# A change to a kernel

A Trainium2 kernel in raw Bass. Each change is traced through the code before it is run; then its result is given, and at the end why.

## The inputs

From the reference program:

~~~python
D_MODEL = 1024
BATCH = 1
SEQ = 512
DEPTH = 2
GRID_W = 64
CTX_LEN = 256
EPS = 1e-6
F32 = jnp.float32
N_EVEN = (DEPTH + 1) // 2
N_ODD = DEPTH // 2
DA_HEADS = 4
DA_QK_DIM = 64
DA_V_DIM = 2 * DA_QK_DIM
DA_SCALE = DA_QK_DIM ** -0.5
DA_QBLOCK = 128
ROPE_THETA = 10000.0
ROPE_PAIRS = DA_QK_DIM // 4
DA_QW = DA_HEADS * 2 * DA_QK_DIM
DA_VW = DA_HEADS * DA_V_DIM
DA_IN = 2 * DA_QW + DA_VW
GDN_HEADS = 4
GDN_DK = 128
GDN_DV = 128
GDN_CONV = 4
GDN_CHUNK = 64
GDN_W = GDN_HEADS * GDN_DK
GDN_VW = GDN_HEADS * GDN_DV
GDN_IN = 2 * GDN_W + 2 * GDN_VW + 4 * GDN_HEADS
L0_IN = DA_IN + GDN_IN
MIX0_OUT = DA_VW + GDN_VW
LRU_WIDTH = D_MODEL
LRU_BLOCKS = 8
LRU_BW = LRU_WIDTH // LRU_BLOCKS
LRU_CONV = 4
LRU_C = 8.0
FFN_HIDDEN = int(math.ceil(8 * D_MODEL / 3 / 256)) * 256
kernel_name = "hybrid_diffattn_gdn_rglru_prefix_dit"
~~~

The reference program's inputs, by name, type and shape:

~~~text
x: float32 [1, 512, 1024]
c: float32 [1, 1024]
ctx: float32 [1, 256, 1024]
c_ctx: float32 [1024]
ev_norm1: float32 [1, 1024]
ev_norm2: float32 [1, 1024]
ev_ada_w: float32 [1, 1024, 6144]
ev_ada_b: float32 [1, 6144]
ev_w_in: float32 [1, 1024, 3600]
ev_w_out: float32 [1, 1024, 1024]
ev_q_norm: float32 [1, 64]
ev_k_norm: float32 [1, 64]
ev_lam_q1: float32 [1, 64]
ev_lam_k1: float32 [1, 64]
ev_lam_q2: float32 [1, 64]
ev_lam_k2: float32 [1, 64]
ev_sub_norm: float32 [1, 128]
ev_gdn_conv: float32 [1, 4, 1536]
ev_gdn_a_log: float32 [1, 2, 4]
ev_gdn_dt_bias: float32 [1, 2, 4]
ev_gdn_o_norm: float32 [1, 128]
ev_ffn_w_gu: float32 [1, 1024, 5632]
ev_ffn_w_down: float32 [1, 2816, 1024]
od_norm1: float32 [1, 1024]
od_norm2: float32 [1, 1024]
od_ada_w: float32 [1, 1024, 6144]
od_ada_b: float32 [1, 6144]
od_w_in: float32 [1, 1024, 2048]
od_conv_w: float32 [1, 4, 1024]
od_conv_b: float32 [1, 1024]
od_w_r: float32 [1, 2, 8, 128, 128]
od_b_r: float32 [1, 2, 1024]
od_w_i: float32 [1, 2, 8, 128, 128]
od_b_i: float32 [1, 2, 1024]
od_lam: float32 [1, 2, 1024]
od_w_out: float32 [1, 1024, 1024]
od_ffn_w_gu: float32 [1, 1024, 5632]
od_ffn_w_down: float32 [1, 2816, 1024]
~~~

## The kernel

This version passes the check below. Parts that the changes do not touch are left out, as marked.

~~~python
import concourse.bass as bass
from concourse import mybir
import numpy as np
P = 128
D = 1024
KD = D // P
CT, LT = 256, 512
T = CT + LT
TC = T // 2
NTT = T // P
NCT = CT // P
CP, LP, TP = 2, 2 + CT + 2, 774
PADDED = TP - 4
F = 2816
KH = F // 2 // P
H = 4
EPS = 1e-6
LAMBDA_INIT = 0.2
GRID_W = 64
NU0 = 28
SCOLS = 16
def shape_constants():
# ... lines 23 to 44 left out
class Gemm:
    def __init__(self, name, n, k, kind, segs, after, flush=False):
        self.name, self.n, self.k, self.kind, self.segs, self.flush = name, n, k, kind, segs, flush
        self.act_out = {"both": n, "dve": 0, "act": n, "turns": n // 2}[kind]
        self.dve_out = {"both": n, "dve": n, "act": 0, "turns": n // 2}[kind]
        self.pend = None if after is None or after.flush else after.last_group
        self.last_group = segs[-1][2]
        self.ub = after.ub + after.n if after else 0
        self.ea = after.ea + after.act_out if after else 6
        self.ed = after.ed + after.dve_out if after else 6
def build(nc, A, out, stop=99, dump=None):
    f32, f32r = mybir.dt.float32, mybir.dt.float32r
    ALU, ACT, AX = mybir.AluOpType, mybir.ActivationFunctionType, mybir.AxisListType
    ds = bass.ds
    BASE = (nc.sbuf_base + 31) // 32 * 32
    place = [BASE]
    def at(off, name, shape, dt=f32):
        return nc.alloc_sbuf_tensor_at(name, [P] + list(shape), dt, offset=off)
    def region(nbytes):
        off = place[0]
        place[0] += (nbytes + 31) // 32 * 32
        return off
    R_X = region(4 * KD * T)
    R_Y = region(8 * KD * T)
    R_U = region(4 * NU0 * TP)
    R_W = region(4 * 2 * KH * P)
    R_S = region(8 * 2 * KH * P)
    R_A = region(4 * 2 * KD * P)
    X = at(R_X, "X", [KD, T])
    YH = at(R_Y, "YH", [KD, T], f32r)
    YL = at(R_Y + 4 * KD * T, "YL", [KD, T], f32r)
    U = at(R_U, "U", [NU0, TP])
    WRAW = at(R_W, "WRAW", [2, KH * P])
    WHI = at(R_S, "WHI", [2, KH * P], f32r)
    WLO = at(R_S + 4 * 2 * KH * P, "WLO", [2, KH * P], f32r)
    ARAW = at(R_A, "ARAW", [2, D])
    def small(name, shape, dt=f32):
        n = 4
        for s in shape:
            n *= s
        return at(region(n), name, shape, dt)
    CST = small("CST", [3, P])
    IDENT, ONES, HEADS = CST[:, 0, :], CST[:, 1, :], CST[:, 2, :]
    VT = small("VT", [3, P])
    SC = small("SC", [2 * KD])
    MOD = [small(f"MOD{l}", [48, 2]) for l in range(2)]
    AN = small("AN", [2, KD, 2])
    R_C = region(8 * D)
    ACC = at(R_C, "ACC", [2, D])
    EPSC = small("EPSC", [1])
    RS = at(R_U + 79872, "RS", [T])
    SQA = at(R_U + 82944, "SQA", [T])
    WSR = at(R_U + 82944, "WSR", [KD, SCOLS])
    WSH = at(R_U + 83456, "WSH", [KD, SCOLS], f32r)
    WSL = at(R_U + 83968, "WSL", [KD, SCOLS], f32r)
    SG = small("SG", [NTT, SCOLS])
    assert place[0] <= 229368, place[0]
    XTOK = at(R_U, "XTOK", [NTT, D])
    VR = at(R_U + 4 * NTT * D, "VR", [3, P])
    CR = at(R_U + 4 * NTT * D + 4 * 3 * P, "CR", [P])
    AFIRST = [at(R_Y, "AFIRST0", [6, 2 * D]), at(R_U + 28672, "AFIRST1", [2, 2 * D])]
    SQ = at(R_U + 67584, "SQ", [2, T])
    TMP = at(R_U + 67584 + 8 * T, "TMP", [2, T])
    VK = at(R_Y, "VK", [NTT, H * P])
    PR = at(R_Y + 12288, "PR", [2, 2, T])
    WT = at(R_Y + 24576, "WT", [2, T])
    ROPE = at(R_Y + 30720, "ROPE", [2, LT])
    HSQ = at(R_Y + 34816, "HSQ", [2, PADDED])
    HRS = at(R_Y + 40992, "HRS", [2, PADDED])
    GN = at(R_C, "GN", [16])
    AST = at(R_C + 64, "AST", [24, 8])
    LAM = at(R_C + 832, "LAM", [8])
    OA = at(R_U + 4 * 8 * TP, "OA", [H, T])
    CV = at(R_Y, "CV", [2, PADDED])
    KTOK = at(R_U, "KTOK", [NTT, H, P])
    VTOK = at(R_U + 12288, "VTOK", [NTT, H, P])
    OG = at(R_U + 4 * 20 * TP, "OG", [H, T])
# ... lines 122 to 125 left out
    TRI = at(R_Y + 40960, "TRI", [16, P])
    small_at = [R_C + 1024]
    def gdn_small(name):
        small_at[0] += 192
        return at(small_at[0] - 192, name, [6, 8])
    BETA, GX, GE, GZ, GZ2, GP, GG, GC, GL, EG, EGL, DEC, BEG = [gdn_small(n) for n in (
        "BETA", "GX", "GE", "GZ", "GZ2", "GP", "GG", "GC", "GL", "EG", "EGL", "DEC", "BEG")]
    ALDT = at(R_C + 1024 + 13 * 192, "ALDT", [2, 8])
    EAL = at(R_C + 1024 + 13 * 192 + 64, "EAL", [8])
    OSQ = at(R_U, "OSQ", [2, T])
    ORS = at(R_U + 8 * T, "ORS", [2, T])
    OT = at(R_U + 16 * T, "OT", [2, T])
    OGAIN = at(R_C + 4096, "OGAIN", [2])
    HH = at(R_U, "HH", [KH, T], f32r)
    HL = at(R_U + 4 * KH * T, "HL", [KH, T], f32r)
    SILU = at(R_U + 67584, "SILU", [T])
    HF = at(R_U + 67584 + 4 * T, "HF", [T])
    UG = at(R_U, "UG", [KD, LT])
    XR = at(R_U + 16384, "XR", [KD, TP])
    XC = at(R_U + 41152, "XC", [KD, TP])
    WG = at(R_U + 65920, "WG", [2, 2, KD, P])
    LB = [[at(off + 6176 * b, f"L{n}{b}", [2, PADDED]) for b, n in enumerate("RIA")]
          for off in (R_Y, R_Y + 18528, R_U + 16384)]
    LH = [at(R_Y + 37056, "LH0", [2, PADDED]), at(R_U + 16384 + 18528, "LH1", [2, PADDED])]
    LS = [at(R_C + 64 * b, f"LS{b}", [16]) for b in range(7)]
    OUTT = at(R_U, "OUTT", [LT // P, D])
    G = [nc.alloc_psum_tensor(f"G{s}", [P, 2, 512], f32) for s in range(2)]
    N = nc.alloc_psum_tensor("N", [P, 2, 512], f32)
    MA = nc.alloc_psum_tensor("MA", [P, 2, 512], f32)
    M, ADA = MA[:, 0, :], MA[:, 1, :]
    BANKS = [G[0][:, 0, :], G[0][:, 1, :], G[1][:, 0, :], G[1][:, 1, :]]
    WIN0 = Gemm("win0", NU0, KD, "both", [(0, 4, 2), (4, 8, 3), (8, 12, 4), (12, 14, None)], None)
# ... lines 158 to 169 left out
    GEMMS = [WIN0, WOUT0, GU0A, DN0A, GU0B, DN0B, WIN1X, WIN1G, WOUT1, GU1A, DN1A, GU1B, DN1B]
    sem = nc.alloc_semaphore
    cst_in, vec_in, x_in, ws_in = sem("cst_in"), sem("vec_in"), sem("x_in"), sem("ws_in")
    vr_zero, small_set = sem("vr_zero"), sem("small_set")
    vec_t, vt_set, sc_set = sem("vec_t"), sem("vt_set"), sem("sc_set")
    x_t = sem("x_t")
    raw_full = [sem("raw_full0"), sem("raw_full1")]
    hi_split, lo_split, mm_done = sem("hi_split"), sem("lo_split"), sem("mm_done")
    evac_act, evac_dve = sem("evac_act"), sem("evac_dve")
    ada_full = [sem("ada_full0"), sem("ada_full1")]
    ada_first = [sem(f"ada_first{b}") for b in range(4)]
    c_in, c_t, sqa_set = sem("c_in"), sem("c_t"), sem("sqa_set")
    ada_used, ada_red, mod_set, gain_set = sem("ada_used"), sem("ada_red"), sem("mod_set"), sem("gain_set")
    sq_done, sq_mm, rs_done, tmp_done, yh_done, yl_done = (
        sem("sq_done"), sem("sq_mm"), sem("rs_done"), sem("tmp_done"), sem("yh_done"), sem("yl_done"))
    ws_split, sg_mm, sg_set = sem("ws_split"), sem("sg_mm"), sem("sg_set")
    dump_in = sem("dump_in")
    rope_in, mask_in, ald_in = sem("rope_in"), sem("mask_in"), sem("ald_in")
    gn_set, lam_prod, lam_mm, lam_exp, lam_set = sem("gn_set"), sem("lam_prod"), sem("lam_mm"), sem("lam_exp"), sem("lam_set")
    hsq_done, hsq_mm, hln_done, hrs_done, hn_done = sem("hsq_done"), sem("hsq_mm"), sem("hln_done"), sem("hrs_done"), sem("hn_done")
    rope_sw, rope_cos, rope_done = sem("rope_sw"), sem("rope_cos"), sem("rope_done")
# ... lines 191 to 235 left out
    NVEC = len(rows) + len(halves)
    V0, V1, V2 = VT[:, 0, :], VT[:, 1, :], VT[:, 2, :]
    def wtile(w, k0, kn, col, n=P):
        return w[k0 * P:(k0 + kn) * P, :].rearrange("(k p) c -> p k c", p=P)[:, :, ds(col, n)]
    def sp_unit(sp, g, i, s, src):
        if not (isinstance(i, int) and g.ub + 2 * i + s < 2):
            sp.wait_ge(lo_split, g.ub + 2 * i + s - 1)
        sp.dma_start(WRAW[:, s, 0:g.k * P].rearrange("p (k c) -> p k c", c=P), src).then_inc(raw_full[s], 16)
    def act_hi(act, g, i, s):
        act.wait_ge(raw_full[s], 16 * (g.ub // 2 + i + 1))
        if not (isinstance(i, int) and g.ub + 2 * i + s < 2):
            act.wait_ge(mm_done, g.ub + 2 * i + s - 1)
        nc.scalar.activation(WHI[:, s, 0:g.k * P], WRAW[:, s, 0:g.k * P], ACT.Copy).then_inc(hi_split, 1)
    def act_stream(act, g, out, started=False, then=None):
        if not started:
            for s in range(2):
# ... lines 252 to 257 left out
        for s in range(2):
            if then:
                act_hi(act, then, 0, s)
            if out:
                out(g.n // 2 - 1, s)
    def sp_stream(sp, g, src, started=False):
        for i0, i1, gi in g.segs:
            def pair(i):
                for s in range(2):
                    if not (started and isinstance(i, int) and i == 0):
                        sp_unit(sp, g, i, s, src(i, s))
                    if gi is not None:
                        sp_ada(sp, gi, i - i0, s)
            first = i0
            if i0 == 0 or gi == 2:
                pair(i0)
                first = i0 + 1
            with sp.Fori(first, i1) as i:
                pair(i)
    def pe_stream(pe, g, chunks, hi, lo, ready):
        def product(i, s):
            return pe_products(s, g.k, chunks, hi, lo, ready if isinstance(i, int) and i == 0 and s == 0 else None)
        pe.wait_ge(evac_act, g.ea)
        pe.wait_ge(evac_dve, g.ed)
        def unit(i, s):
            pe.wait_ge(lo_split, g.ub + 2 * i + s + 1)
            if not (isinstance(i, int) and i == 0):
                if g.kind in ("both", "act"):
                    pe.wait_ge(evac_act, g.ea + 2 * i + s - 1)
                if g.kind in ("both", "dve"):
                    pe.wait_ge(evac_dve, g.ed + 2 * i + s - 1)
                if g.kind == "turns":
                    pe.wait_ge(evac_dve if s else evac_act, (g.ed if s else g.ea) + i)
            product(i, s).then_inc(mm_done, 1)
        pend = g.pend
        for i0, i1, gi in g.segs:
            unit(i0, 0)
            if pend is not None:
                pe_ada_sum(pe, pend)
            unit(i0, 1)
            with pe.Fori(i0 + 1, i1) as i:
                for s in range(2):
                    unit(i, s)
            pend = gi
        if g.flush and pend is not None:
            pe_ada_sum(pe, pend)
    def dve_stream(dve, g, out):
        pend = g.pend
        for i0, i1, gi in g.segs:
            for s in range(2):
                out(i0, s)
                if gi is not None:
                    dve_ada(dve, gi, 0, s)
                if pend is not None:
                    dve_mod(dve, pend)
                    pend = None
            with dve.Fori(i0 + 1, i1) as i:
                for s in range(2):
                    out(i, s)
                    if gi is not None:
                        dve_ada(dve, gi, i - i0, s)
            pend = gi
        if g.flush and pend is not None:
            dve_mod(dve, pend)
    def pool_lo(pool, g, norm=None):
        def low(i, s):
            pool.wait_ge(hi_split, g.ub + 2 * i + s + 1)
            nc.gpsimd.tensor_tensor(WLO[:, s, 0:g.k * P], WRAW[:, s, 0:g.k * P],
                                    WHI[:, s, 0:g.k * P].bitcast(f32), ALU.subtract).then_inc(lo_split, 1)
        def add(i, s):
            t0 = segs(norm)[0][0]
            u = 2 * i + s
            pool.wait_ge(sq_done, KD * norm + u + 1)
            pool.wait_ge(sqa_set, (KD + 1) * (norm - 1) + u + 1)
            nc.gpsimd.tensor_tensor(SQA[:, t0:T], SQA[:, t0:T], SQ[:, s, t0:T], ALU.add).then_inc(sqa_set, 1)
        if norm is None:
            with pool.Fori(0, g.n // 2) as i:
# ... lines 335 to 343 left out
        if norm == 3:
            pool.wait_ge(ug_set, KD)
        nc.gpsimd.memset(SQA[:], 0.0).then_inc(sqa_set, 1)
        with pool.Fori(1, g.n // 2) as i:
            for s in range(2):
# ... lines 349 to 352 left out
    def act_squares(act, g, norm):
        t0 = segs(norm)[0][0]
        def out(i, s):
            u = 2 * i + s
            act.wait_ge(evac_dve, g.ed + u + 1)
            act.wait_ge(sqa_set, (KD + 1) * (norm - 1) + u)
            nc.scalar.activation(SQ[:, s:s + 1, t0:T], X[:, ds(u, 1), t0:T], ACT.Square).then_inc(sq_done, 1)
        return out
    def pe_products(s, kn, chunks, hi, lo, ready=None):
        for k in range(kn):
            if ready:
                ready(k)
            wh, wl = WHI[:, s, k * P:(k + 1) * P], WLO[:, s, k * P:(k + 1) * P]
            for c, (t0, n) in enumerate(chunks):
                o = G[s][:, c, 0:n]
                nc.tensor.matmul(o, wl, hi[:, k, t0:t0 + n], start=k == 0, stop=False)
                nc.tensor.matmul(o, wh, lo[:, k, t0:t0 + n], start=False, stop=False)
                last = nc.tensor.matmul(o, wh, hi[:, k, t0:t0 + n], start=False, stop=k == kn - 1)
        return last
    PADS = [(0, CP), (CP + CT, LP), (LP + LT, TP)]
    pads_set = sem("pads_set")
    BOTH = [(0, TC), (TC, TC)]
    def slab(gi, k):
        w = A["ev_ada_w" if gi < 6 else "od_ada_w"][0]
        return w.rearrange("(k p) c -> p k c", p=P)[:, ds(k, 1), D * (gi % 6):D * (gi % 6 + 1)]
    def first_slab(k):
        return AFIRST[0][:, k, :] if k < 6 else AFIRST[1][:, k - 6, :]
    def sp_ada(sp, gi, j, s):
        r = 8 * (gi - 2) + 2 * j + s
        if not (isinstance(j, int) and r < 2):
            sp.wait_ge(ada_used, r - 1)
        sp.dma_start(ARAW[:, s:s + 1, :], slab(gi, 2 * j + s)).then_inc(ada_full[s], 16)
    def dve_ada(dve, gi, j, s):
        dve.wait_ge(ada_full[s], 16 * (4 * (gi - 2) + j + 1))
        if isinstance(j, int) and j == 0 and s == 0:
            dve.wait_ge(ada_red, gi)
        else:
            dve.wait_ge(ada_used, 8 * (gi - 2) + 2 * j + s)
        for c in range(2):
            if isinstance(j, int) and j == 0 and s == 0:
                last = nc.vector.tensor_scalar(ACC[:, c, :], ARAW[:, s, :], SC[:, c:c + 1], None, ALU.mult)
            else:
                last = nc.vector.scalar_tensor_tensor(ACC[:, c:c + 1, :], ARAW[:, s:s + 1, :], SC[:, ds(2 * (2 * j + s) + c, 1)],
                                                      ACC[:, c:c + 1, :], ALU.mult, ALU.add)
        last.then_inc(ada_used, 1)
    def pe_ada_sum(pe, gi):
        pe.wait_ge(ada_used, 8 * (gi - 1))
        for f in range(KD):
            for c in range(2):
                o = ADA[:, 16 * gi + 2 * f + c:16 * gi + 2 * f + c + 1]
                last = nc.tensor.matmul(o, ACC[:, c, f * P:(f + 1) * P], ONES[:, 0:1], start=True, stop=True)
        last.then_inc(ada_red, 1)
    def dve_mod(dve, gi):
        dve.wait_ge(ada_red, max(gi + 1, 2))
        l, v = gi // 6, gi % 6
        return nc.vector.tensor_tensor(
            MOD[l][:, 8 * v:8 * v + 8, :], ADA[:, 16 * gi:16 * gi + 16].rearrange("p (u c) -> p u c", c=2),
            V0[:, 32 + 48 * l + 8 * v:40 + 48 * l + 8 * v].unsqueeze(2).broadcast_to([P, KD, 2]), ALU.add).then_inc(mod_set, 1)
    def segs(n):
        return [(CT, T, 0)] if n == 3 else [(0, CT, 1), (CT, T, 0)]
    def nchunks(n):
        return [(CT, LT)] if n == 3 else BOTH
    def act_norm(act, n, between=None):
        t0 = segs(n)[0][0]
        chunks = nchunks(n)
# ... lines 418 to 424 left out
        for c, (a, m) in enumerate(chunks):
            nc.scalar.activation(RS[:, a:a + m], N[:, c, 0:m], ACT.Ln, bias=EPSC[:, 0:1], scale=1.0 / D).then_inc(rs_done, 1)
        act.wait_ge(rs_done, 3 * n + len(chunks))
        nc.scalar.activation(RS[:, t0:T], RS[:, t0:T], ACT.Exp, scale=-0.5).then_inc(rs_done, 1)
        if between:
            between()
# ... lines 431 to 436 left out
    def pe_norm_first(pe, k):
        pe.wait_ge(sq_done, k + 1)
        for c, (a, m) in enumerate(BOTH):
            last = nc.tensor.matmul(N[:, c, 0:m], ONES, SQ[:, k % 2, a:a + m], start=k == 0, stop=k == KD - 1)
        last.then_inc(sq_mm, 1)
    def pe_norm(pe, n):
        pe.wait_ge(sqa_set, (KD + 1) * n)
        for c, (a, m) in enumerate(nchunks(n)):
            last = nc.tensor.matmul(N[:, c, 0:m], ONES, SQA[:, a:a + m], start=True, stop=True)
        last.then_inc(sq_mm, 1)
    def ready_norm(pe, n):
        return lambda k: pe.wait_ge(yl_done, KD * n + k + 1)
    def dve_norm(dve, n):
        dve.wait_ge(rs_done, 3 * n + len(nchunks(n)) + 1)
        def scaled(k):
            if k >= 2:
                dve.wait_ge(yl_done, KD * n + k - 1)
            for a, b, cond in segs(n):
                last = nc.vector.scalar_tensor_tensor(TMP[:, k % 2, a:b], X[:, k, a:b], AN[:, n % 2, k, cond:cond + 1],
                                                      RS[:, a:b], ALU.mult, ALU.mult)
            last.then_inc(tmp_done, 1)
        scaled(0)
        for k in range(KD):
            if k + 1 < KD:
                scaled(k + 1)
            dve.wait_ge(yh_done, KD * n + k + 1)
            dve.wait_ge(tmp_done, KD * n + k + 1)
            for a, b, cond in segs(n):
                last = nc.vector.scalar_tensor_tensor(
                    YL[:, k, a:b], TMP[:, k % 2, a:b], MOD[n // 2][:, 24 * (n % 2) + k, cond:cond + 1],
                    YH[:, k, a:b].bitcast(f32), ALU.add, ALU.subtract)
            last.then_inc(yl_done, 1)
    def dve_gain(n):
        l = n // 2
        return nc.vector.scalar_tensor_tensor(
            AN[:, n % 2, :, :], MOD[l][:, 24 * (n % 2) + 8:24 * (n % 2) + 16, :], 1.0,
            V0[:, 8 * n:8 * n + 8].unsqueeze(2).broadcast_to([P, KD, 2]), ALU.add, ALU.mult)
    FLAT = [G[s][:].rearrange("p a b -> p (a b)") for s in range(2)]
    HC = PADDED // 2
    def act_headnorm(act, group, first, width, busy):
        nc.scalar.preload_act_table_set("natural_log_exp_and_others")
        def pair(i):
            for s in range(2):
                if not isinstance(i, int):
                    busy(i, s)
                nc.scalar.activation(HSQ[:, s:s + 1, :], U[:, ds(first + 2 * i + s, 1), CP:CP + PADDED],
                                     ACT.Square).then_inc(hsq_done, 1)
            for s in range(2):
                act.wait_ge(hsq_mm, 8 * group + 2 * i + s + 1)
                nc.scalar.activation(HRS[:, s, :].rearrange("p (a b) -> p a b", a=2), G[s][:, :, 0:HC], ACT.Ln,
                                     bias=EPSC[:, 0:1], scale=1.0 / width).then_inc(hln_done, 1)
                act.wait_ge(hln_done, 8 * group + 2 * i + s + 1)
                nc.scalar.activation(HRS[:, s, :], HRS[:, s, :], ACT.Exp, scale=-0.5).then_inc(hrs_done, 1)
        pair(0)
        with act.Fori(1, 4) as i:
            pair(i)
    def pe_headnorm(pe, group, matrix):
        with pe.Fori(0, 4) as i:
            for s in range(2):
                pe.wait_ge(hsq_done, 8 * group + 2 * i + s + 1)
                for c in range(2):
                    last = nc.tensor.matmul(G[s][:, c, 0:HC], matrix, HSQ[:, s, c * HC:(c + 1) * HC], start=True, stop=True)
                last.then_inc(hsq_mm, 1)
    def dve_headnorm(dve, group, first, i, s):
        dve.wait_ge(hrs_done, 8 * group + 2 * i + s + 1)
        u = U[:, ds(first + 2 * i + s, 1), CP:CP + PADDED]
        nc.vector.scalar_tensor_tensor(u, u, GN[:, ds(8 * group + 2 * i + s, 1)], HRS[:, s:s + 1, :],
                                       ALU.mult, ALU.mult).then_inc(hn_done, 1)
    ITEMS = [(qt, h) for qt in range(NTT) for h in range(H)]
    def qcol(qt):
        return CP + qt * P if qt < NCT else LP + (qt - NCT) * P
    def keys(qt):
        return (256, 512, NCT) if qt < NCT else (256, 1024, NTT)
    def pe_scores(pe, j):
        qt, h = ITEMS[j]
        for m in range(2):
            if j:
                pe.wait_ge(ex_done, 2 * (j - 1) + m + 1)
            r = slice(64 * m, 64 * m + 64)
            q = U[r, h, qcol(qt):qcol(qt) + P]
            last = nc.tensor.matmul(FLAT[m][:, 256:512], q, U[r, H + h, CP:CP + CT], start=True, stop=True)
            if qt >= NCT:
                last = nc.tensor.matmul(FLAT[m][:, 512:1024], q, U[r, H + h, LP:LP + LT], start=True, stop=True)
            last.then_inc(sc_mm, 1)
    def dve_softmax_max(dve, j):
        a, b, _ = keys(ITEMS[j][0])
        for m in range(2):
            dve.wait_ge(sc_mm, 2 * j + m + 1)
            nc.vector.reduce_max(AST[:, j, m:m + 1], FLAT[m][:, a:b], AX.X).then_inc(max_set, 1)
        for m in range(2):
            dve.wait_ge(max_set, 2 * j + m + 1)
            nc.vector.tensor_scalar(AST[:, j, 2 + m:3 + m], AST[:, j, m:m + 1], -0.125, None, ALU.mult).then_inc(nb_set, 1)
    def act_exp(act, j):
        a, b, _ = keys(ITEMS[j][0])
        for m in range(2):
            act.wait_ge(nb_set, 2 * j + m + 1)
            if j >= 2:
                act.wait_ge(wt_mm, j - 1)
            nc.scalar.activation(PR[:, j % 2, m, 0:b - a], FLAT[m][:, a:b], ACT.Exp, bias=AST[:, j, 2 + m:3 + m],
                                 scale=0.125, accum_out=AST[:, j, 4 + m:5 + m]).then_inc(ex_done, 1)
    def dve_combine(dve, j):
        a, b, _ = keys(ITEMS[j][0])
        n = b - a
        p0, p1 = PR[:, j % 2, 0, 0:n], PR[:, j % 2, 1, 0:n]
        dve.wait_ge(ex_done, 2 * j + 2)
        nc.vector.reciprocal(AST[:, j, 6:8], AST[:, j, 4:6]).then_inc(rec_set, 1)
        dve.wait_ge(rec_set, 3 * j + 1)
        nc.vector.tensor_scalar(AST[:, j, 7:8], AST[:, j, 7:8], LAM[:, 4:5], None, ALU.mult).then_inc(rec_set, 1)
        nc.vector.tensor_scalar(p0, p0, AST[:, j, 6:7], None, ALU.mult).then_inc(rec_set, 1)
        dve.wait_ge(rec_set, 3 * j + 3)
        nc.vector.scalar_tensor_tensor(p0, p1, AST[:, j, 7:8], p0, ALU.mult, ALU.add).then_inc(w_set, 1)
    NFLAT = N[:].rearrange("p a b -> p (a b)")
    OBANK = [M, ADA]
    def pe_weights_t(pe, j):
        _, _, kt = keys(ITEMS[j][0])
        pe.wait_ge(w_set, j + 1)
        if j:
            pe.wait_ge(wt_set, j)
        for t in range(kt):
            last = nc.tensor.transpose(NFLAT[:, t * P:(t + 1) * P], PR[:, j % 2, 0, t * P:(t + 1) * P], IDENT)
        last.then_inc(wt_mm, 1)
    def act_weights_t(act, j):
        _, _, kt = keys(ITEMS[j][0])
        act.wait_ge(wt_mm, j + 1)
        if j >= 2:
            act.wait_ge(pv_mm, j - 1)
        nc.scalar.activation(WT[:, j % 2, 0:kt * P], NFLAT[:, 0:kt * P], ACT.Copy).then_inc(wt_set, 1)
    def pe_values(pe, j):
        _, h = ITEMS[j]
        _, _, kt = keys(ITEMS[j][0])
        pe.wait_ge(wt_set, j + 1)
        if j >= 2:
            pe.wait_ge(oa_set, j - 1)
        for t in range(kt):
            last = nc.tensor.matmul(OBANK[j % 2][:, 0:P], VK[:, t, h * P:(h + 1) * P], WT[:, j % 2, t * P:(t + 1) * P],
                                    start=t == 0, stop=t == kt - 1)
        last.then_inc(pv_mm, 1)
    def act_output(act, j):
        qt, h = ITEMS[j]
        act.wait_ge(pv_mm, j + 1)
        nc.scalar.activation(OA[:, h, qt * P:(qt + 1) * P], OBANK[j % 2][:, 0:P], ACT.Copy).then_inc(oa_set, 1)
    def dve_softplus(dve, x, e, z, z2, p, done, count):
        def step(ins):
            nonlocal count
            count += 1
            ins.then_inc(done, 1)
            dve.wait_ge(done, count)
# ... lines 584 to 593 left out
    ORDER = [[0, 1, 2, 3, 4, 5], [1, 0, 5, 4, 3, 2]]
    GBANK = [[G[0][:, 0, :], G[0][:, 1, :], G[1][:, 0, :]], [G[1][:, 1, :], N[:, 0, :], N[:, 1, :]]]
    LEVELS = 7
    def heads(ap):
        return ap.rearrange("p (h c) -> p h c", c=P)
    def per_head(table, d, j):
        return table[:, j, 4 * d:4 * d + 4].unsqueeze(2).broadcast_to([P, H, P])
    def all_heads(mask):
        return mask.unsqueeze(1).broadcast_to([P, H, P])
# ... lines 603 to 621 left out
    def pe_finish(pe):
        for o in range(8):
            pe.wait_ge(osq_done, o + 1)
            if o >= 2:
                pe.wait_ge(oln_done, o - 1)
            for c in range(2):
                last = nc.tensor.matmul(G[o % 2][:, c, 0:TC], ONES, OSQ[:, o % 2, c * TC:(c + 1) * TC], start=True, stop=True)
            last.then_inc(osq_mm, 1)
# ... lines 630 to 652 left out
    MODF = [MOD[l][:].rearrange("p a b -> p (a b)") for l in range(2)]
    def dve_residual(dve, g, l, v):
        parts = ([(0, 0, CT, 0, 1), (0, CT, TC, CT, 0), (1, 0, TC, TC, 0)] if l == 0 else [(0, 0, LT, CT, 0)])
        def out(i, s):
            dve.wait_ge(mm_done, g.ub + 2 * i + s + 1)
            for c, a, b, t0, cond in parts:
                x = X[:, ds(2 * i + s, 1), t0:t0 + b - a]
                last = nc.vector.scalar_tensor_tensor(x, G[s][:, c:c + 1, a:b], MODF[l][:, ds(2 * (8 * v + 2 * i + s) + cond, 1)],
                                                      x, ALU.mult, ALU.add)
            last.then_inc(evac_dve, 1)
        dve_stream(dve, g, out)
    def ffn_tokens(l):
        return (2, 0, TC, slice(0, T)) if l == 0 else (1, 0, LT, slice(CT, T))
    def result(s, l):
        c, a, b, _ = ffn_tokens(l)
        return G[s][:, 0:c, a:b]
    def chunked(ap, l):
        return ap.rearrange("p (a b) -> p a b", a=ffn_tokens(l)[0])
    def act_gate_up(act, g, l, hb, then):
        tok = ffn_tokens(l)[3]
        def out(i, s):
            if s == 0:
                act.wait_ge(mm_done, g.ub + 2 * i + 1)
                if not (isinstance(i, int) and i == 0):
                    act.wait_ge(evac_dve, g.ed + i)
                nc.scalar.activation(chunked(SILU[:, tok], l), result(0, l), ACT.Silu).then_inc(evac_act, 1)
            else:
                act.wait_ge(evac_dve, g.ed + i + 1)
                nc.scalar.activation(HH[:, ds(i, 1), tok], HF[:, tok].unsqueeze(1), ACT.Copy).then_inc(hh_set, 1)
        act_stream(act, g, out, started=True, then=then)
    def dve_gate_up(dve, g, l, hb):
        tok = ffn_tokens(l)[3]
        def out(i, s):
            if s == 0:
                return
            dve.wait_ge(mm_done, g.ub + 2 * i + 2)
            dve.wait_ge(evac_act, g.ea + i + 1)
            if not (isinstance(i, int) and i == 0 and hb == 0):
                dve.wait_ge(hl_set, KH * hb + i)
            nc.vector.tensor_tensor(chunked(HF[:, tok], l), chunked(SILU[:, tok], l), result(1, l), ALU.mult).then_inc(evac_dve, 1)
            dve.wait_ge(hh_set, KH * hb + i + 1)
            dve.wait_ge(evac_dve, g.ed + i + 1)
            nc.vector.tensor_tensor(HL[:, ds(i, 1), tok], HF[:, tok].unsqueeze(1), HH[:, ds(i, 1), tok].bitcast(f32),
                                    ALU.subtract).then_inc(hl_set, 1)
        dve_stream(dve, g, out)
    def gate_up_src(l, half):
        w = A["ev_ffn_w_gu" if l == 0 else "od_ffn_w_gu"][0]
        return lambda i, s: wtile(w, 0, KD, F * s + KH * P * half + i * P)
    def down_src(l, half):
        w = A["ev_ffn_w_down" if l == 0 else "od_ffn_w_down"][0]
        return lambda i, s: wtile(w, KH * half, KH, (2 * i + s) * P)
    LAT = [(CT, LT)]
    FFNS = [(GU0A, DN0A, 0), (GU0B, DN0B, 0), (GU1A, DN1A, 1), (GU1B, DN1B, 1)]
    def act_ffn(act, hb):
        gu, dn, l = FFNS[hb]
        act_gate_up(act, gu, l, hb, dn)
        at_dn = GEMMS.index(dn)
        act_stream(act, dn, act_squares(act, dn, 2) if hb == 1 else None, started=True,
                   then=GEMMS[at_dn + 1] if at_dn + 1 < len(GEMMS) else None)
    def pe_ffn(pe, hb):
        gu, dn, l = FFNS[hb]
        chunks = BOTH if l == 0 else LAT
        pe_stream(pe, gu, chunks, YH, YL, ready_norm(pe, 1 + 2 * l) if hb % 2 == 0 else None)
        pe_stream(pe, dn, chunks, HH, HL, lambda k: pe.wait_ge(hl_set, KH * hb + k + 1))
    def dve_ffn(dve, hb):
        gu, dn, l = FFNS[hb]
        dve_gate_up(dve, gu, l, hb)
        dve_residual(dve, dn, l, 5)
    GB = [G[0], G[1], N, MA]
# ... lines 722 to 740 left out
        sp_stream(sp, WIN0, win0_src, started=True)
# ... lines 742 to 799 left out
    def _(pool):
        nc.gpsimd.memset(VR[:], 0.0).then_inc(vr_zero, 1)
        nc.gpsimd.memset(EPSC[:], EPS).then_inc(small_set, 1)
        pool.wait_ge(ws_split, 1)
        nc.gpsimd.tensor_tensor(WSL[:], WSR[:], WSH[:].bitcast(f32), ALU.subtract).then_inc(ws_split, 1)
        pool_lo(pool, WIN0)
        if stop == 1:
# ... lines 807 to 820 left out
        for n in range(6):
            for d in range(2):
                q, j = 2 * n + d, ORDER[d][n]
                if n:
                    pool.wait_ge(su_mm, q - 1)
                nc.gpsimd.tensor_tensor(gb["AB", d][:], all_heads(IDENT), per_head(GC, d, j), ALU.mult).then_inc(dg_set, 1)
            for d in range(2):
                q, j = 2 * n + d, ORDER[d][n]
# ... lines 829 to 881 left out
    def _(act):
        act.dma_start(XTOK[:, 0:NCT, :], A["ctx"][0].rearrange("(t p) d -> p t d", p=P)).then_inc(x_in, 16)
        act.dma_start(XTOK[:, NCT:NTT, :], A["x"][0].rearrange("(t p) d -> p t d", p=P)).then_inc(x_in, 16)
        act.wait_ge(c_t, 1)
        nc.scalar.activation(SC[:].rearrange("p (k c) -> p c k", c=2), M[:, 0:16].rearrange("p (c k) -> p c k", c=2),
                             ACT.Silu).then_inc(sc_set, 1)
        for q in range(0, 2 * NTT, 2):
            act.wait_ge(x_t, q + 1)
# ... lines 890 to 894 left out
        def first_splits():
            act.wait_ge(ws_in, 16)
            nc.scalar.activation(WSH[:], WSR[:], ACT.Copy).then_inc(ws_split, 1)
            for s in range(2):
                act_hi(act, WIN0, 0, s)
        act_norm(act, 0, first_splits)
        g = WIN0
        def out(i, s):
            act.wait_ge(mm_done, g.ub + 2 * i + s + 1)
            nc.scalar.activation(U[:, ds(2 * i + s, 1), LP + P:LP + LT], G[s][:, 1:2, 0:TC], ACT.Copy).then_inc(evac_act, 1)
        act_stream(act, g, out, started=True)
        if stop == 1:
            return
        act.wait_ge(evac_dve, g.ed + g.dve_out)
        act_headnorm(act, 0, 0, 64, lambda i, s: act.wait_ge(rope_done, 2 * i + s - 1))
        act.wait_ge(lam_mm, 1)
        nc.scalar.activation(LAM[:, 2:4], M[:, 0:2], ACT.Exp).then_inc(lam_exp, 1)
        for t in range(NTT):
            act.wait_ge(vk_t, t + 1)
            nc.scalar.activation(VK[:, t, :], N[:, t % 2, :], ACT.Copy).then_inc(vk_set, 1)
        for j in range(len(ITEMS) + 2):
            if j < len(ITEMS):
                act_exp(act, j)
            if 1 <= j <= len(ITEMS):
# ... lines 919 to 927 left out
        nc.scalar.activation(U[:, 24:28, CP:CP + PADDED], U[:, 24:28, CP:CP + PADDED], ACT.Silu)
        nc.scalar.activation(BETA[:], SG[:, :, 0:8], ACT.Sigmoid).then_inc(gate_act, 1)
        act.wait_ge(silu_done, 12)
        act_headnorm(act, 1, 12, 1, lambda i, s: act.wait_ge(hn_done, 7 + 2 * i + s))
# ... lines 932 to 991 left out
        def out(i, s):
            act.wait_ge(mm_done, WIN1X.ub + 2 * i + s + 1)
            nc.scalar.activation(XR[:, ds(2 * i + s, 1), LP + P:LP + LT], G[s][:, 1:2, 0:TC], ACT.Copy).then_inc(evac_act, 1)
        act_stream(act, WIN1X, out, started=True, then=WIN1G)
        def out(i, s):
            act.wait_ge(mm_done, WIN1G.ub + 2 * i + s + 1)
            nc.scalar.activation(UG[:, ds(2 * i + s, 1), :], G[s][:, 0:1, :], ACT.Gelu_apprx_tanh).then_inc(evac_act, 1)
# ... lines 999 to 1031 left out
        for k in range(KD):
            act.wait_ge(ug_set, k + 1)
            nc.scalar.activation(YH[:, k, CT:T], UG[:, k, :], ACT.Copy).then_inc(gyh_done, 1)
        act_stream(act, WOUT1, act_squares(act, WOUT1, 3), started=True, then=GU1A)
        act.wait_ge(evac_dve, WOUT1.ed + WOUT1.dve_out)
# ... lines 1037 to 1043 left out
    def _(pe):
        pe.wait_ge(cst_in, 16)
        pe.wait_ge(c_in, 32)
        nc.tensor.transpose(M[:, 0:16], CR[0:16, :], IDENT[0:16, 0:16]).then_inc(c_t, 1)
        pe.wait_ge(x_in, 32)
        for q in range(2 * NTT):
# ... lines 1050 to 1054 left out
            last.then_inc(x_t, 1)
        pe.wait_ge(vec_in, 16 * NVEC)
        pe.wait_ge(sc_set, 1)
        for t in range(3):
            last = nc.tensor.transpose(M[:, t * P:(t + 1) * P], VR[:, t, :], IDENT)
        last.then_inc(vec_t, 1)
        for k in range(KD):
            if k % 2 == 0:
                pe.wait_ge(ada_first[k // 2], 32)
            for f in range(2 * KD):
                last = nc.tensor.matmul(ADA[:, 2 * f:2 * f + 2], first_slab(k)[:, f * P:(f + 1) * P],
                                        SC[:, 2 * k:2 * k + 2], start=k == 0 and f == 0, stop=k == KD - 1,
                                        skip_group_check=True)
            if k == KD - 1:
                last.then_inc(ada_red, 2)
            pe_norm_first(pe, k)
        def first_ready(k):
            pe.wait_ge(yl_done, k + 1)
            if k == 0:
                pe.wait_ge(ws_split, 2)
                pe.wait_ge(vt_set, 1)
            for t in range(NTT):
                yh, yl = YH[:, k, t * P:(t + 1) * P], YL[:, k, t * P:(t + 1) * P]
                o = M[:, t * SCOLS:(t + 1) * SCOLS]
                nc.tensor.matmul(o, yl, WSH[:, k, :], start=k == 0 and t == 0, stop=False, skip_group_check=True)
                nc.tensor.matmul(o, yh, WSL[:, k, :], start=False, stop=False, skip_group_check=True)
                last = nc.tensor.matmul(o, yh, WSH[:, k, :], start=False, stop=k == KD - 1, skip_group_check=True)
            if k == KD - 1:
                last.then_inc(sg_mm, 1)
        pe_stream(pe, WIN0, BOTH, YH, YL, first_ready)
        if stop == 1:
            return
        pe.wait_ge(evac_act, WIN0.ea + WIN0.act_out)
        pe.wait_ge(evac_dve, WIN0.ed + WIN0.dve_out)
        pe_headnorm(pe, 0, HEADS)
        pe.wait_ge(lam_prod, 1)
        nc.tensor.matmul(M[:, 0:2], ONES[0:64, :], LAM[0:64, 0:2], start=True, stop=True).then_inc(lam_mm, 1)
        for t in range(NTT):
            if t >= 2:
                pe.wait_ge(vk_set, t - 1)
# ... lines 1095 to 1097 left out
        pe.wait_ge(rope_done, 8)
        pe.wait_ge(vk_set, NTT)
        for j in range(len(ITEMS) + 2):
            if j < len(ITEMS):
# ... lines 1102 to 1112 left out
        for d in range(2):
            nc.tensor.matmul(M[:, 24 * d:24 * d + 24], TRI[:, d, :], GG[:, :, 4 * d:4 * d + 4], start=True, stop=True)
        nc.tensor.matmul(M[:, 48:96], ONES, GG[:], start=True, stop=True).then_inc(gate_mm, 1)
        pe.wait_ge(hn_done, 16)
        for t in range(NTT):
            for v in range(2):
# ... lines 1119 to 1122 left out
                last.then_inc(kv_t, 1)
        pe.wait_ge(kv_act, NTT)
        pe.wait_ge(kv_dve, NTT)
        def four(bank, lhs, rhs, sem_, **kw):
            for h in range(H):
                last = nc.tensor.matmul(bank[:, h * P:(h + 1) * P], lhs(h), rhs(h), start=True, stop=True)
            last.then_inc(sem_, 1)
        for n in range(6):
            for d in range(2):
# ... lines 1132 to 1134 left out
                if n:
                    pe.wait_ge(og_set, q - 1)
                    pe.wait_ge(s_set, q - 1)
                    pe.wait_ge(vn_set, q - 1)
                nc.tensor.matmul(GBANK[d][0], ONES, gb["AB", d][:].rearrange("p h c -> p (h c)"), start=True, stop=True).then_inc(row_mm, 1)
                four(GBANK[d][1], lambda h: U[:, 16 + h, c0:c0 + P], lambda h: U[:, 16 + h, c0:c0 + P], g_mm)
                four(GBANK[d][2], lambda h: U[:, 16 + h, c0:c0 + P], lambda h: U[:, 12 + h, c0:c0 + P], kq_mm)
# ... lines 1142 to 1196 left out
                    nc.tensor.matmul(o, gb["S", d][:, h, :], gb["QG", d][:, h, :], start=True, stop=False)
# ... lines 1198 to 1203 left out
        pe_finish(pe)
        pe_stream(pe, WOUT0, BOTH, YH, YL, lambda k: pe.wait_ge(oyl_done, k + 1))
        pe_norm(pe, 1)
        pe_ffn(pe, 0)
# ... lines 1208 to 1225 left out
        pe.wait_ge(sig_done, 4 * KD)
        pe_stream(pe, WOUT1, LAT, YH, YL, lambda k: pe.wait_ge(gyl_done, k + 1))
        pe_norm(pe, 3)
        pe_ffn(pe, 2)
# ... lines 1230 to 1237 left out
            last.then_inc(out_t, 1)
    @block.vector
    def _(dve):
        for q in range(1, 2 * NTT, 2):
            dve.wait_ge(x_t, q + 1)
            nc.vector.tensor_copy(X[:, 4:8, q // 2 * P:(q // 2 + 1) * P],
                                  BANKS[q % 4].rearrange("p (k c) -> p k c", c=P)).then_inc(evac_dve, 1)
        dve.wait_ge(vec_t, 1)
        nc.vector.tensor_copy(VT[:], M[:, 0:3 * P].rearrange("p (t c) -> p t c", c=P)).then_inc(vt_set, 1)
        dve.wait_ge(vt_set, 1)
        dve_mod(dve, 0)
        dve_mod(dve, 1)
        dve.wait_ge(mod_set, 2)
        dve_gain(0).then_inc(gain_set, 1)
        dve.wait_ge(gain_set, 1)
        dve_norm(dve, 0)
        dve.wait_ge(sg_mm, 1)
        nc.vector.tensor_copy(SG[:], M[:, 0:NTT * SCOLS].rearrange("p (t c) -> p t c", c=SCOLS)).then_inc(sg_set, 1)
        g = WIN0
        for a, b in PADS:
            nc.vector.memset(U[:, :, a:b], 0.0).then_inc(pads_set, 1)
        def out(i, s):
            dve.wait_ge(mm_done, g.ub + 2 * i + s + 1)
            nc.vector.tensor_copy(U[:, ds(2 * i + s, 1), CP:CP + CT], G[s][:, 0:1, 0:CT])
            nc.vector.tensor_copy(U[:, ds(2 * i + s, 1), LP:LP + P], G[s][:, 0:1, CT:TC]).then_inc(evac_dve, 1)
        dve_stream(dve, g, out)
        if stop == 1:
            return
        nc.vector.tensor_copy(GN[:, 0:4], V2[:, 48:49].broadcast_to([P, 4]))
        nc.vector.tensor_copy(GN[:, 4:8], V2[:, 49:50].broadcast_to([P, 4]))
        nc.vector.memset(GN[:, 8:12], float(P) ** -0.5)
        nc.vector.memset(GN[:, 12:16], 1.0).then_inc(gn_set, 1)
        nc.vector.tensor_tensor(LAM[:, 0:1], V2[:, 50:51], V2[:, 51:52], ALU.mult)
        nc.vector.tensor_tensor(LAM[:, 1:2], V2[:, 52:53], V2[:, 53:54], ALU.mult).then_inc(lam_prod, 1)
        dve.wait_ge(gn_set, 1)
        dve.wait_ge(rope_in, 16)
        swap = [(p + 16) % 32 for p in range(32)]
        for i in range(4):
            for s in range(2):
# ... lines 1277 to 1285 left out
                dve.wait_ge(rope_cos, 2 * i + s + 1)
                nc.vector.tensor_tensor(lat, sw, HRS[:, s:s + 1, 0:LT], ALU.add).then_inc(rope_done, 1)
        dve.wait_ge(lam_exp, 1)
        nc.vector.tensor_tensor(LAM[:, 4:5], LAM[:, 3:4], LAM[:, 2:3], ALU.subtract).then_inc(lam_set, 1)
        dve.wait_ge(lam_set, 1)
        nc.vector.tensor_scalar(LAM[:, 4:5], LAM[:, 4:5], -LAMBDA_INIT, None, ALU.add).then_inc(lam_set, 1)
        dve.wait_ge(lam_set, 2)
        for j in range(len(ITEMS) + 1):
# ... lines 1294 to 1297 left out
        if stop == 2:
            return
        dve.wait_ge(pads_set, 3)
        dve.wait_ge(oa_set, len(ITEMS))
        def conv(i):
            for s in range(2):
                cv = CV[:, s:s + 1, :]
                def tap(k):
                    return U[:, ds(12 + 2 * i + s, 1), k:k + PADDED], V2[:, ds(12 * k + 2 * i + s, 1)]
# ... lines 1307 to 1310 left out
                for a, k in enumerate((0, 1, 3)):
                    x, w = tap(k)
                    dve.wait_ge(cv_tap, 3 * (2 * i + s) + a + 1)
                    nc.vector.scalar_tensor_tensor(cv, x, w, cv, ALU.mult, ALU.add).then_inc(cv_tap if k < 3 else cv_done, 1)
        conv(0)
        with dve.Fori(1, 6) as i:
            conv(i)
        dve.wait_ge(ald_in, 32)
        nc.vector.tensor_tensor(GX[:], SG[:, :, 8:16], ALDT[:, 1, :].unsqueeze(1).broadcast_to([P, 6, 8]), ALU.add).then_inc(gate_dve, 1)
        with dve.Fori(0, 4) as i:
            for s in range(2):
# ... lines 1322 to 1337 left out
        for n in range(6):
            for d in range(2):
                q, j = 2 * n + d, ORDER[d][n]
                E, ET = gb["E", d][:], gb["ET", d][:]
# ... lines 1342 to 1350 left out
            for d in range(2):
                q, j = 2 * n + d, ORDER[d][n]
                E, ET = gb["E", d][:], gb["ET", d][:]
# ... lines 1354 to 1360 left out
            for d in range(2):
                dve.wait_ge(ab_set, 14 * n + d + 1)
                if n:
                    dve.wait_ge(su_mm, 2 * n + d - 1)
                nc.vector.tensor_tensor(gb["TB", d][:], all_heads(IDENT), gb["AB", d][:], ALU.subtract).then_inc(t_first, 1)
            for lv in range(1, LEVELS):
                for d in range(2):
                    dve.wait_ge(rp_mm, 12 * n + 2 * (lv - 1) + d + 1)
                    R = gb["RB", d][:]
                    nc.vector.tensor_tensor(R, R, heads(GBANK[d][2]), ALU.subtract).then_inc(r_upd, 1)
            for d in range(2):
                q, j = 2 * n + d, ORDER[d][n]
                S = gb["S", d][:]
                dve.wait_ge(o_mm, q + 1)
                og = OG[:, :, j * P:(j + 1) * P]
                if q:
                    dve.wait_ge(og_set, q)
                nc.vector.tensor_tensor(og, og, heads(GBANK[d][0]), ALU.add).then_inc(og_set, 1)
                nc.vector.tensor_tensor(S, S, per_head(EGL, d, j), ALU.mult).then_inc(sd_set, 1)
                dve.wait_ge(sd_set, q + 1)
                dve.wait_ge(su_mm, q + 1)
                nc.vector.tensor_tensor(S, S, heads(GBANK[d][1]), ALU.add).then_inc(s_set, 1)
        if stop == 3:
            return
# ... lines 1385 to 1406 left out
        def out(i, s):
            dve.wait_ge(mm_done, WIN1X.ub + 2 * i + s + 1)
            nc.vector.tensor_copy(XR[:, ds(2 * i + s, 1), CP:CP + CT], G[s][:, 0:1, 0:CT])
            nc.vector.tensor_copy(XR[:, ds(2 * i + s, 1), LP:LP + P], G[s][:, 0:1, CT:TC]).then_inc(evac_dve, 1)
        dve_stream(dve, WIN1X, out)
        dve.wait_ge(evac_dve, WIN1X.ed + WIN1X.dve_out)
# ... lines 1413 to 1426 left out
        CTX, LATS = slice(0, CT), slice(LP - CP, LP - CP + LT)
# ... lines 1428 to 1465 left out
_INS = ["x", "c", "ctx", "c_ctx", "ev_norm1", "ev_norm2", "ev_ada_w", "ev_ada_b", "ev_w_in", "ev_w_out",
# ... lines 1467 to 1470 left out
def kernel(**inputs):
# ... lines 1472 to 1479 left out
    for name, a in given:
        arrays[f"in_{name}_dram"] = a
        aps[name] = nc.dram_tensor(f"in_{name}_dram", a.shape, _mybir.dt.from_np(a.dtype), kind="ExternalInput").ap()
    out = nc.dram_tensor("out_0_dram", (1, LT, D), _mybir.dt.float32, kind="ExternalOutput").ap()
# ... lines 1484 to 1487 left out
~~~

## The check

Each version is built for the chip and then run in the instruction-level simulator with its race detector on. The run must end, and the outputs must be finite and agree with the reference within bounds. A version can fail by a data race, a semaphore race, a deadlock, NaN or inf, wrong values, a read of memory that it has not written, or a refusal by the build. The simulator fills memory that was never written with NaN and refuses most reads of bytes that still belong to an earlier tile. The race detector takes semaphore waits and drains, with what follows from them, as order. Queue order serves between TensorE's matmuls and transposes, except in the row-tile case below; on another engine it does not order a compute instruction's write after an earlier compute instruction's read, whatever the distance. It also counts as data races, when nothing orders them, two engines on one PSUM bank and 32-partition quadrant, reads included; two matmuls from different row tiles of one tiling mode into one bank and quadrant; and two Pool instructions in which different Q7 cores both read or both write the same 16 partitions, the cores being counted from each operand's start partition. A wait on an engine's compute instruction covers its earlier compute instructions. Most reads of SBUF or PSUM bytes last written under another tensor's name are refused, padding included.

## Change 1, to the kernel above

~~~diff
--- before.py
+++ after.py
@@ -97,6 +97,7 @@
     WSR = at(R_U + 82944, "WSR", [KD, SCOLS])
     WSH = at(R_U + 83456, "WSH", [KD, SCOLS], f32r)
     WSL = at(R_U + 83968, "WSL", [KD, SCOLS], f32r)
+    SGF = at(R_U + 84480, "SGF", [T])
     SG = small("SG", [NTT, SCOLS])
     assert place[0] <= 229368, place[0]
     XTOK = at(R_U, "XTOK", [NTT, D])
@@ -178,7 +179,8 @@
     evac_act, evac_dve = sem("evac_act"), sem("evac_dve")
     ada_full = [sem("ada_full0"), sem("ada_full1")]
     ada_first = [sem(f"ada_first{b}") for b in range(4)]
-    c_in, c_t, sqa_set = sem("c_in"), sem("c_t"), sem("sqa_set")
+    c_in, c_t, sqa_set, sg_t = sem("c_in"), sem("c_t"), sem("sqa_set"), sem("sg_t")
+    acc_set = sem("acc_set")
     ada_used, ada_red, mod_set, gain_set = sem("ada_used"), sem("ada_red"), sem("mod_set"), sem("gain_set")
     sq_done, sq_mm, rs_done, tmp_done, yh_done, yl_done = (
         sem("sq_done"), sem("sq_mm"), sem("rs_done"), sem("tmp_done"), sem("yh_done"), sem("yl_done"))
@@ -396,7 +398,10 @@
                                                       ACC[:, c:c + 1, :], ALU.mult, ALU.add)
         last.then_inc(ada_used, 1)
     def pe_ada_sum(pe, gi):
-        pe.wait_ge(ada_used, 8 * (gi - 1))
+        if gi:
+            pe.wait_ge(ada_used, 8 * (gi - 1))
+        else:
+            pe.wait_ge(acc_set, KD)
         for f in range(KD):
             for c in range(2):
                 o = ADA[:, 16 * gi + 2 * f + c:16 * gi + 2 * f + c + 1]
@@ -1061,27 +1066,31 @@
         for k in range(KD):
             if k % 2 == 0:
                 pe.wait_ge(ada_first[k // 2], 32)
-            for f in range(2 * KD):
-                last = nc.tensor.matmul(ADA[:, 2 * f:2 * f + 2], first_slab(k)[:, f * P:(f + 1) * P],
+            for f in range(KD):
+                last = nc.tensor.matmul(ADA[:, 16 + 2 * f:18 + 2 * f], first_slab(k)[:, D + f * P:D + (f + 1) * P],
                                         SC[:, 2 * k:2 * k + 2], start=k == 0 and f == 0, stop=k == KD - 1,
                                         skip_group_check=True)
             if k == KD - 1:
-                last.then_inc(ada_red, 2)
+                last.then_inc(ada_red, 1)
             pe_norm_first(pe, k)
+        pe_ada_sum(pe, 0)
         def first_ready(k):
             pe.wait_ge(yl_done, k + 1)
             if k == 0:
                 pe.wait_ge(ws_split, 2)
-                pe.wait_ge(vt_set, 1)
-            for t in range(NTT):
-                yh, yl = YH[:, k, t * P:(t + 1) * P], YL[:, k, t * P:(t + 1) * P]
-                o = M[:, t * SCOLS:(t + 1) * SCOLS]
-                nc.tensor.matmul(o, yl, WSH[:, k, :], start=k == 0 and t == 0, stop=False, skip_group_check=True)
-                nc.tensor.matmul(o, yh, WSL[:, k, :], start=False, stop=False, skip_group_check=True)
-                last = nc.tensor.matmul(o, yh, WSH[:, k, :], start=False, stop=k == KD - 1, skip_group_check=True)
+                pe.wait_ge(rs_done, 3)
+            for c, (a, n) in enumerate(BOTH):
+                o = N[0:SCOLS, c, 0:n]
+                nc.tensor.matmul(o, WSL[:, k, :], YH[:, k, a:a + n], start=k == 0, stop=False)
+                nc.tensor.matmul(o, WSH[:, k, :], YL[:, k, a:a + n], start=False, stop=False)
+                last = nc.tensor.matmul(o, WSH[:, k, :], YH[:, k, a:a + n], start=False, stop=k == KD - 1)
             if k == KD - 1:
                 last.then_inc(sg_mm, 1)
         pe_stream(pe, WIN0, BOTH, YH, YL, first_ready)
+        pe.wait_ge(sg_t, 1)
+        for t in range(NTT):
+            last = nc.tensor.transpose(M[:, t * SCOLS:(t + 1) * SCOLS], SGF[0:SCOLS, t * P:(t + 1) * P], IDENT[0:SCOLS, 0:SCOLS])
+        last.then_inc(sg_mm, 1)
         if stop == 1:
             return
         pe.wait_ge(evac_act, WIN0.ea + WIN0.act_out)
@@ -1244,6 +1253,20 @@
                                   BANKS[q % 4].rearrange("p (k c) -> p k c", c=P)).then_inc(evac_dve, 1)
         dve.wait_ge(vec_t, 1)
         nc.vector.tensor_copy(VT[:], M[:, 0:3 * P].rearrange("p (t c) -> p t c", c=P)).then_inc(vt_set, 1)
+        for k in range(KD):
+            if k % 2 == 0:
+                dve.wait_ge(ada_first[k // 2], 32)
+            if k == 0:
+                dve.wait_ge(sc_set, 1)
+            else:
+                dve.wait_ge(acc_set, k)
+            for c in range(2):
+                if k == 0:
+                    last = nc.vector.tensor_scalar(ACC[:, c, :], first_slab(k)[:, 0:D], SC[:, c:c + 1], None, ALU.mult)
+                else:
+                    last = nc.vector.scalar_tensor_tensor(ACC[:, c, :], first_slab(k)[:, 0:D], SC[:, 2 * k + c:2 * k + c + 1],
+                                                          ACC[:, c, :], ALU.mult, ALU.add)
+            last.then_inc(acc_set, 1)
         dve.wait_ge(vt_set, 1)
         dve_mod(dve, 0)
         dve_mod(dve, 1)
@@ -1252,7 +1275,7 @@
         dve.wait_ge(gain_set, 1)
         dve_norm(dve, 0)
         dve.wait_ge(sg_mm, 1)
-        nc.vector.tensor_copy(SG[:], M[:, 0:NTT * SCOLS].rearrange("p (t c) -> p t c", c=SCOLS)).then_inc(sg_set, 1)
+        nc.vector.tensor_copy(SGF[0:SCOLS].rearrange("p (a b) -> p a b", a=2), N[0:SCOLS, :, 0:TC]).then_inc(sg_t, 1)
         g = WIN0
         for a, b in PADS:
             nc.vector.memset(U[:, :, a:b], 0.0).then_inc(pads_set, 1)
@@ -1261,6 +1284,8 @@
             nc.vector.tensor_copy(U[:, ds(2 * i + s, 1), CP:CP + CT], G[s][:, 0:1, 0:CT])
             nc.vector.tensor_copy(U[:, ds(2 * i + s, 1), LP:LP + P], G[s][:, 0:1, CT:TC]).then_inc(evac_dve, 1)
         dve_stream(dve, g, out)
+        dve.wait_ge(sg_mm, 2)
+        nc.vector.tensor_copy(SG[:], M[:, 0:NTT * SCOLS].rearrange("p (t c) -> p t c", c=SCOLS)).then_inc(sg_set, 1)
         if stop == 1:
             return
         nc.vector.tensor_copy(GN[:, 0:4], V2[:, 48:49].broadcast_to([P, 4]))
~~~

### Trace

1. The hunks, in order.
 - `SGF = at(R_U + 84480, "SGF", [T])`: a new SBUF name, 3072 bytes per partition.
 - New semaphores `sg_t`, `acc_set`.
 - `pe_ada_sum`: for `gi == 0` waits `acc_set >= KD`.
 - PE start: the slab matmuls cover only columns D..2D into ADA columns 16..31, `ada_red` +1, then `pe_ada_sum(pe, 0)`.
 - `first_ready`: the gate projection goes to `N[0:16, c, 0:384]` with YH/YL moving; `vt_set` wait goes, `rs_done >= 3` comes.
 - PE after the WIN0 stream: waits `sg_t`, six transposes SGF -> M, `sg_mm` to 2.
 - DVE: eight accumulation steps into ACC from the first slabs.
 - DVE: the copy M -> SG becomes N -> SGF, +1 `sg_t`; after `dve_stream` a wait `sg_mm >= 2` and the copy M -> SG.

2. Slab split, values and counts. ADA column 2f+c for f 0..7 holds part 0, 16+2f+c holds part 1. The PE matmul now writes `16 + 2 * f:18 + 2 * f` from slab column D+fP, which is part 1. `pe_ada_sum(0)` writes columns 0..15 from `ACC[:, c, fP:(f+1)P]` against a ones column, which sums over the partitions. Its `start=True` clears written-bits in the ADA bank, but the part 1 group has already finished, and per the Trainium skill's PSUM page only bits are cleared, not data. `ada_red` is 1, then 2; `dve_mod` waits `max(gi + 1, 2)` = 2 for both parts. This closes.

3. ACC ordering. k=0 waits `sc_set`, and every even k waits `ada_first[k // 2] >= 32`, the value PE also uses. k=1..7 wait `acc_set >= k`, so each read of ACC follows the previous step's completion. PE waits for 8. The next writer, `dve_ada(2, 0, 0)`, waits `ada_red >= 2`, reached at PE's last read of ACC. Does DVE's read of AFIRST0 (R_Y..R_Y+49152) collide with YH? The DVE norm comes after `dve_mod`, which waits for `ada_red` 2 and hence for `acc_set` 8. The YH writes are in left-out `act_norm` lines; the printed `tmp_done` chain starts after that point. AFIRST1 at R_U+28672 is overwritten by U only after mm_done. No fault is shown.

4. Does the new use of N in `first_ready` collide with the norm? ACT reads N with two Ln operations (`rs_done` 1, 2) and runs Exp on RS (3). PE waits for 3, so both N reads are done. Output partitions are 0..15, one group per bank, 384 columns of 4 bytes = 1536 bytes, within 2 KiB. k=0 starts and k=7 stops. WSL@YH, WSH@YL and WSH@YH are the three product terms. DVE reads N after `sg_mm >= 1`, and PE's next N write is far later. The removed `vt_set` wait guarded M against the VT copy; the first new M write follows `sg_t`, which is incremented by a DVE instruction after that copy. Closed by `pe.wait_ge(sg_t, 1)`.

5. Where does SGF lie? `R_U = region(4 * NU0 * TP)`: 4 x 28 x 774 = 86688 bytes, a multiple of 32, so R_W = R_U + 86688. SGF spans R_U + 84480 to R_U + 84480 + 3072 = R_U + 87552. It therefore runs 864 bytes past U into R_W. Elements 552..767 of SGF are elements 0..215 of `WRAW[:, 0, :]`. WIN0 uses `WRAW[:, 0, 0:1024]`, so those bytes are live weight data. The other part, 84480..86688, lies in U's unit 27 (83592..86688).

6. Is DVE's write of SGF ordered against the stream into WRAW slot 0? Writer one: `nc.vector.tensor_copy(SGF[0:SCOLS]...)`, waiting for `sg_mm >= 1`, which PE raises at k=7 of unit 0, before `mm_done` 1. Writer two: SP, `sp_unit` for i=1, s=0, writes `WRAW[:, 0, 0:1024]` after `lo_split >= g.ub + 2*1 + 0 - 1` = 1. PE's unit 0 waited `lo_split >= 1` too, so Pool's and ACT's reads of unit 0 are ordered before DVE's write. The DMA for unit 2 hangs on that same `lo_split` 1 and on nothing from DVE's copy: within `sp_stream` the SP queue before it holds only pair(0)'s ada loads, r=0 and 1, which skip their waits. In the other direction, DVE's copy knows nothing of `raw_full[0]` reaching 32, because PE at that point has waited only for `lo_split` 1. So two writes to partitions 0..15, elements 0..215 of slot 0, have no order either way. Left-out `act_stream` lines cannot supply it: neither the SP wait nor the DVE wait passes through them.

7. What follows for the readers? `act_hi` of unit 2 needs `raw_full[0] >= 32` and `mm_done >= 1`. DVE's copy is released slightly before `mm_done` 1 and is not waited for by ACT, so ACT's read of WRAW slot 0 is unordered with the SGF write as well. If the copy has landed on top of the DMA data, those bytes carry SGF's name and gate values, and the read under WRAW would be refused. If the DMA lands last, SGF's columns 552..767 are lost instead.

8. Does SGF survive inside U? The next DVE instructions are `nc.vector.memset(U[:, :, a:b], 0.0)` for PADS (0,2), (258,260), (772,774). For unit 27 the middle pad is 83592 + 1032 = 84624..84632, which is SGF elements 36..37; the last is 86680..86688, elements 550..551. Later unit 27's evacuation writes U columns 2..257 and 260..771, covering the rest of SGF's part in U. PE reads SGF only after `pe_stream` has issued all 28 units. Its transpose would thus read bytes last written under U, and PE waits for no evacuation of unit 27 either, so that is a second race.

9. Other places. The transposes use fp32 `SGF[0:SCOLS, ...]` with `IDENT[0:16, 0:16]` and give [128, 16] in M, legal. `sg_mm` counts 1 then 2 match the waits. No cycle appears: PE waits for `sg_t`, raised by DVE after `sg_mm` 1, before DVE enters the stream; DVE waits for `sg_mm` 2 only after its stream. DVE's M -> SG copy follows the transposes.

10. Weighing. The accumulation split and the N routing hold. The placement of SGF does not. Met first is DVE's copy into SGF, during WIN0's unit 0, against SP's unit 2 DMA into WRAW slot 0, unordered on every schedule. The foreign-name reads come after it: ACT's read of WRAW after `mm_done` 1 depends on landing order, and PE's read of SGF is at the end of WIN0. The forecast is a data race, with a refused read as the runner-up.

Verdict before the run: it fails with a data race (chance of passing: 2 in 100).

### Result

The version failed with a data race.

~~~text
RaceCondition: Single-core race (core 0)
WRITE(SGF_70) without proper synchronization with prior op WRITE(WRAW_53) that updates raw_full0 to 32, but this WRITE only waited on raw_full0 >= 16. The prior op is SDMA packets on HWDGE queue of SP (qSPDynamicHW) engines 0,1,2,3,4,5,6,7,8,9,10,11,12,13,14,15 (#38 on engine 0).
Prior Instruction I-216 :  SP DMACopy out=[dt.float32@WRAW_53_set:[[2816, 128], [128, 8], [1, 128]], R64[SP_bcreg0_lo:SP_bcreg0_hi]] in=[dt.float32@in_ev_w_in_dram_set:R[SP_tmp_214][[3600, 128], [460800, 8], [1, 128]], R64[SP_bcreg0_lo:SP_bcreg0_hi]] queue=qSPDynamicHW mode=Copy oob_is_err=True cce_op=AluOpType.bypass single_packet=False ant_dge_precooked=True  update:S[raw_full0]+=16
Current Instruction I-10942 : DVE TensorCopy wait:S[sg_mm]>=1 out=[dt.float32@SGF_70_set:[[768, 16], [1, 768]]] in=[dt.float32@N_set:[[1024, 16], [512, 2], [1, 384]]]  update:S[sg_t]++1
~~~

## Trying a fix

Steps 5 and 6 found it: `I-10942` writes `SGF_70` after `sg_mm` 1, knowing only `raw_full0` 16, while the `WRAW_53` load raises it to 32. Step 8's overwrites in U need the same cure, a place idle throughout WIN0: WRAW's columns 1024..1407 in both slots.

~~~diff
--- before.py
+++ after.py
@@ -98,5 +98,5 @@
     WSH = at(R_U + 83456, "WSH", [KD, SCOLS], f32r)
     WSL = at(R_U + 83968, "WSL", [KD, SCOLS], f32r)
-    SGF = at(R_U + 84480, "SGF", [T])
+    SGF = WRAW[:, :, KD * P:KH * P]
     SG = small("SG", [NTT, SCOLS])
     assert place[0] <= 229368, place[0]
@@ -1090,5 +1090,6 @@
         pe.wait_ge(sg_t, 1)
         for t in range(NTT):
-            last = nc.tensor.transpose(M[:, t * SCOLS:(t + 1) * SCOLS], SGF[0:SCOLS, t * P:(t + 1) * P], IDENT[0:SCOLS, 0:SCOLS])
+            last = nc.tensor.transpose(M[:, t * SCOLS:(t + 1) * SCOLS], SGF[0:SCOLS, t // 3, t % 3 * P:(t % 3 + 1) * P],
+                                       IDENT[0:SCOLS, 0:SCOLS])
         last.then_inc(sg_mm, 1)
         if stop == 1:
@@ -1276,5 +1277,5 @@
         dve_norm(dve, 0)
         dve.wait_ge(sg_mm, 1)
-        nc.vector.tensor_copy(SGF[0:SCOLS].rearrange("p (a b) -> p a b", a=2), N[0:SCOLS, :, 0:TC]).then_inc(sg_t, 1)
+        nc.vector.tensor_copy(SGF[0:SCOLS, :, :], N[0:SCOLS, :, 0:TC]).then_inc(sg_t, 1)
         g = WIN0
         for a, b in PADS:
~~~

WIN0 loads and reads only columns 0..1023 of each slot, so the two tails of 384 columns hold the 768 tokens exactly, outside U and under WRAW's own name. Token block t sits in slot t // 3. The eleven-block load of DN0A comes after the transposes through `mm_done`, `hi_split` and `lo_split`. No space or count is added. What remains is a left-out tensor laid over R_W or a fault hidden later; success is likely. Chance of passing: 85 in 100.

The patched version passed the check.

The pass confirms that the tails of WRAW's two slots are free for the gate values until the transposes have read them. It was not run on a chip. The patch cures the fault by placement, adds no wait and keeps the whole change. U's overwrite of SGF was never tested alone. That no left-out tensor lies over R_W was a guess, and DN0A's eleven-block load rests partly on left-out Gemm lines. The loads of WIN0's first two units are also left out (`sp_stream` is called with `started=True`), so that they stop at column 1023 is inferred.

## Why change 1 failed

The deciding rule is the check's own: a DMA's write and an engine's write to the same bytes need an order that follows from semaphore waits or drains. Before the change nothing was staged here. The gate projection stayed in M and was copied straight to SG, which has its own region, and no printed tensor but WRAW was placed at R_W.

A chip can be harmed: either weights or gate values are overwritten, and the Trainium skill's architecture page calls unsynchronised access to the same memory a real hazard (not run).

The trace in hindsight. Steps 5 and 6 decided it: the 864-byte overrun, then `lo_split` 1 as the gate on both sides. Their sums recount correctly. Step 3 is false in "AFIRST1 at R_U+28672 is overwritten by U only after mm_done": the failing code's `nc.vector.memset(U[:, :, a:b], 0.0)` writes pads there after `sg_mm >= 1`, with no `mm_done` wait. It is harmless, since the slab readers finish before `ada_red` 2. Step 8's second fault, U overwriting SGF before the transposes, was not reached by a run; the patched version keeps SGF out of U. Step 3 leaves the YH writes, and step 6 `act_stream`, as left out.

To carry over. When a buffer is placed at a fixed offset inside a region, add its size to the offset and compare with the region's end. Then find who reads or writes every overlapped byte, pad memsets and prefetch DMAs included, from the buffer's first write until its last read.
